# A change to a kernel

A Trainium2 kernel in Tile. Each change is traced through the code before it is run; then its result is given, and at the end why.

## The inputs

From the reference program:

~~~python
D_MODEL = 1024
BATCH = 1
SEQ = 2048
DEPTH = 1
CONV_WIDTH = D_MODEL
CONV_KERNEL = 31
HEAD_DIM = 64
N_Q_HEADS = 16
N_KV_HEADS = 4
GROUP = N_Q_HEADS // N_KV_HEADS
ATTN_WIDTH = N_Q_HEADS * HEAD_DIM
KV_WIDTH = N_KV_HEADS * HEAD_DIM
WINDOW = 128
BLOCK = 128
ROPE_THETA = 10000.0
RMS_EPS = 1e-5
LN_EPS = 1e-5
N_BRANCHES = 2
SECTION_WIDTHS = (
    2 * CONV_WIDTH,
    CONV_WIDTH,
    ATTN_WIDTH,
    KV_WIDTH,
    KV_WIDTH,
    ATTN_WIDTH,
    N_BRANCHES * D_MODEL,
)
SPLIT_POINTS = tuple(int(v) for v in np.cumsum(SECTION_WIDTHS)[:-1])
IN_WIDTH = sum(SECTION_WIDTHS)
kernel_name = "hybrid_conformer_conv_swa_sink_gated_block"
_drawn_inputs = setup_inputs
def setup_inputs(seed: int = 0) -> dict:
    key = jax.random.key(seed)
    ks = jax.random.split(key, 13)
    f32 = jnp.float32
    x = jax.random.normal(ks[0], (BATCH, SEQ, D_MODEL), f32)
    norm_g = 1.0 + 0.02 * jax.random.normal(ks[1], (DEPTH, D_MODEL), f32)
    w_in = jax.random.normal(ks[2], (DEPTH, D_MODEL, IN_WIDTH), f32) * D_MODEL ** -0.5
    conv_dw_w = jax.random.normal(ks[3], (DEPTH, CONV_KERNEL, CONV_WIDTH), f32) * CONV_KERNEL ** -0.5
    conv_dw_b = 0.02 * jax.random.normal(ks[4], (DEPTH, CONV_WIDTH), f32)
    conv_ln_g = 1.0 + 0.02 * jax.random.normal(ks[5], (DEPTH, CONV_WIDTH), f32)
    conv_ln_b = 0.02 * jax.random.normal(ks[6], (DEPTH, CONV_WIDTH), f32)
    w_conv_out = jax.random.normal(ks[7], (DEPTH, CONV_WIDTH, D_MODEL), f32) * CONV_WIDTH ** -0.5
    attn_sinks = 0.5 * jax.random.normal(ks[8], (DEPTH, N_Q_HEADS), f32)
    w_attn_out = jax.random.normal(ks[9], (DEPTH, ATTN_WIDTH, D_MODEL), f32) * ATTN_WIDTH ** -0.5
    w_out = jax.random.normal(ks[10], (DEPTH, D_MODEL, D_MODEL), f32) * D_MODEL ** -0.5
    final_norm_g = 1.0 + 0.02 * jax.random.normal(ks[11], (D_MODEL,), f32)
    return {"x": x, "norm_g": norm_g, "w_in": w_in, "conv_dw_w": conv_dw_w,
            "conv_dw_b": conv_dw_b, "conv_ln_g": conv_ln_g, "conv_ln_b": conv_ln_b,
            "w_conv_out": w_conv_out, "attn_sinks": attn_sinks, "w_attn_out": w_attn_out,
            "w_out": w_out, "final_norm_g": final_norm_g}
def setup_inputs(seed=0):
    import zlib
    import numpy as np
    out = dict(_drawn_inputs(seed))
    spreads = {}
    factors = {'norm_g': 8.0,
     'conv_dw_b': 25.215,
     'conv_ln_g': 108.55,
     'conv_ln_b': 106.38,
     'attn_sinks': 200.0,
     'final_norm_g': 22.616}
    for name, (base, spread) in spreads.items():
        noise = np.random.default_rng([zlib.crc32(name.encode()), seed]).standard_normal(out[name].shape)
        drawn = base * np.exp(spread * noise) if base else spread * noise
        out[name] = __import__('jax').numpy.asarray(drawn.astype(out[name].dtype))
    for name, factor in factors.items():
        out[name] = (out[name] * factor).astype(out[name].dtype)
    return out
~~~

## The kernel

This version passes the check below. Parts that the changes do not touch are left out, as marked.

~~~python
from collections import deque
from contextlib import ExitStack
from itertools import cycle
import numpy as np
import concourse.bass as bass
import concourse.tile as tile
from concourse import mybir
from concourse._compat import with_exitstack
from concourse.masks import make_identity
F32 = mybir.dt.float32
F32R = mybir.dt.float32r
I32 = mybir.dt.int32
# ... lines 13 to 15 left out
P = 128
S = 2048
D = 1024
KC = D // P
T = 1024
NSWEEP = S // T
NB = T // P
TH = 512
TAPS = 31
HALO = TAPS - 1
HD = 64
NH = 16
NKV = 4
# ... lines 29 to 48 stand in the diff
    slots = ctx.enter_context(tc.tile_pool(name="slots", bufs=1))
    stage = ctx.enter_context(tc.tile_pool(name="stage", bufs=3))
    work = ctx.enter_context(tc.tile_pool(name="work", bufs=2))
    mm_ps = ctx.enter_context(tc.tile_pool(name="mm_ps", bufs=3, space=bass.MemoryType.PSUM))
    tp_ps = ctx.enter_context(tc.tile_pool(name="tp_ps", bufs=3, space=bass.MemoryType.PSUM))
# ... lines 54 to 62 stand in the diff
    H = [f"h{i}" for i in range(16)]
    A = [f"a{i}" for i in range(16)]
    C = [f"c{i}" for i in range(8)]
    WIDE = set(C) | {"a14", "a15", "h14", "h15"}
    def slot(tag, shape, dt, name):
        n = int(np.prod(shape[1:]))
        full = HALO + T + 2 if tag in WIDE else 1024
        t = slots.tile([P, full], dt, tag=tag, name=name)
        v = t[:, 0:n]
        if len(shape) == 3:
            v = v.rearrange("p (a b) -> p a b", b=shape[2])
        elif len(shape) == 4:
            v = v.rearrange("p (a b c) -> p a b c", b=shape[2], c=shape[3])
# ... lines 76 to 95 stand in the diff
    causal = const.tile([P, P], F32, name="causal")
    dve.memset(causal, 1.0)
    pool.affine_select(out=causal, in_=causal, pattern=[[-1, P]], compare_op=ALU.is_ge, fill=0.0,
                       base=0, channel_multiplier=1)
    causal_i = causal.bitcast(I32).unsqueeze(1).broadcast_to([P, GQ, P])
    eps = const.tile([P, 2], F32, name="eps_t")
    dve.memset(eps, EPS)
    act.activation(out=eps[:, 1:2], in_=eps[:, 0:1], func=AF.Sqrt)
    eps = eps[:, 0:1]
    sink_bc = const.tile([P, NH], F32, name="sink_bc")
# ... lines 106 to 122 stand in the diff
    def cbias(c):
        return par[:, c, TAPS + 1:TAPS + 2]
    def lng(c):
        return par[:, c, TAPS + 2:TAPS + 3]
    def lnb(c):
        return par[:, c, TAPS + 3:TAPS + 4]
    glu_halo = const.tile([P, KC, HALO], F32, name="glu_halo")
# ... lines 130 to 137 stand in the diff
        bg = deque()
        soon = deque()
        bg_t = 0.0
        every = 2.0
        def spend(self, us):
            self.t += us
            if self.soon:
                self.soon.popleft()()
            while True:
                if self.bg and self.bg_t <= self.t:
                    self.bg.popleft()()
                    self.bg_t += self.every
# ... lines 150 to 156 stand in the diff
                        self.step(c[1], c[2])
                        break
                else:
                    return
        def step(self, chain, ok):
            got = next(chain, None)
            if got is not None:
                self.t += got[0]
# ... lines 165 to 170 stand in the diff
        def finish(self):
            self.finish_bg()
            while self.late:
                self.t = max(self.t, min(c[0] for c in self.late))
                self.spend(0.1)
        def run(self, items):
            held = None
            for item in items:
                item[0]()
                if held is not None:
                    for us in held[1]():
                        self.spend(us)
                held = item
            for us in held[1]():
                self.spend(us)
            self.finish()
    line = Line()
    def split_lo(out_, full, hi, eng):
        eng.tensor_tensor(out=out_, in0=full, in1=f(hi), op=ALU.subtract)
    def load_w(src, name):
        parts = []
        for kh in range(2):
            raw = stage.tile([P, 4, P], F32, tag="raw", name=f"raw_{name}{kh}")
            nc.sync.dma_start(out=raw, in_=src[:, 4 * kh:4 * kh + 4, :])
            hi = stage.tile([P, 4, P], F32R, tag="whi", name=f"whi_{name}{kh}")
            lo = stage.tile([P, 4, P], F32R, tag="wlo", name=f"wlo_{name}{kh}")
            act.copy(hi, raw)
# ... lines 198 to 209 stand in the diff
                    r = rhs(k, half)
                    for i, (a, b) in enumerate(((whi, r[:, 0, :]), (whi, r[:, 1, :]), (wlo, r[:, 0, :]))):
                        pe.matmul(out=ps, lhsT=a, rhs=b, start=(k == 0 and i == 0),
                                  stop=(k == KC - 1 and i == 2))
# ... lines 214 to 220 stand in the diff
    def make_tiles(tags, half, name):
        return [slot(tags[half * 8 + k], [P, 2, TH], F32R, f"{name}{half}_{k}") for k in range(KC)]
    raw_tags = cycle(("raw", "whi", "wlo"))
    def raw_tile(name):
        return stage.tile([P, TH], F32, tag=next(raw_tags), name=name)
    def build_h(s, b, tiles):
        r0 = s * T + b * P
        xt, ss = [], work.tile([P, 2], F32, tag="ss", name=f"ss{s}_{b}")
        for i in range(2):
            xh = raw_tile(f"x{s}_{b}_{i}")
            nc.sync.dma_start(out=xh, in_=x2[r0:r0 + P, i * TH:(i + 1) * TH])
            act.activation(out=t2k(f"sq{s}_{b}_{i}"), in_=xh, func=AF.Square,
                           accum_out=ss[:, i:i + 1])
            xt.append(xh)
        rs = work.tile([P, 2], F32, tag="rs", name=f"rs{s}_{b}")
        dve.tensor_tensor(out=rs[:, 0:1], in0=ss[:, 0:1], in1=ss[:, 1:2], op=ALU.add)
        act.activation(out=rs[:, 1:2], in_=rs[:, 0:1], func=AF.Sqrt, bias=eps, scale=1.0 / D)
        dve.reciprocal(out=rs[:, 0:1], in_=rs[:, 1:2])
        for i in range(2):
            dve.tensor_scalar(out=xt[i], in0=xt[i], scalar1=rs[:, 0:1], scalar2=None, op0=ALU.mult)
        yield 0.0, 8.0
        for i in range(2):
            tp = tp_ps.tile([P, 4, P], F32, tag="tp", name=f"tpx{s}_{b}_{i}")
# ... lines 244 to 248 left out
            c0 = (b % 4) * P
# ... lines 250 to 257 left out
    def build_h_first(half, xs):
        ss = work.tile([P, 2, 4], F32, tag="ss0", name=f"ssf{half}")
        for j in range(4):
            xt = xs[j]
            sq = slot(C[j], [P, D], F32, f"sqf{half}_{j}")
            act.activation(out=sq, in_=xt, func=AF.Square, accum_out=ss[:, 0, j:j + 1])
            act.activation(out=ss[:, 1, j:j + 1], in_=ss[:, 0, j:j + 1], func=AF.Sqrt, bias=eps,
                           scale=1.0 / D)
            dve.reciprocal(out=ss[:, 0, j:j + 1], in_=ss[:, 1, j:j + 1])
            dve.tensor_scalar(out=xt, in0=xt, scalar1=ss[:, 0, j:j + 1], scalar2=None, op0=ALU.mult)
        yield 0.0, 6.0
        if half == 1:
            ht[1] = make_tiles(h_tags[0], 1, "hT0_")
        for k in range(KC):
            tp = tp_ps.tile([P, 4, P], F32, tag="tp", name=f"tpf{half}_{k}")
            for j in range(4):
                pe.transpose(out=tp[:, j, :], in_=xs[j][:, k * P:(k + 1) * P], identity=ident)
            d = ht[half][k].rearrange("p a (j t) -> p a j t", t=P)
            act.activation(out=d[:, 0], in_=tp, func=AF.Copy, scale=g_norm[:, k, :])
            dve.scalar_tensor_tensor(out=d[:, 1], in0=tp, scalar=g_norm[:, k, :], in1=f(d[:, 0]),
                                     op0=ALU.mult, op1=ALU.subtract)
            yield 0.44, 0.8
# ... lines 280 to 282 left out
    def sweep(s):
        AT, HT = a_tags[s], h_tags[s]
# ... lines 285 to 287 left out
        hT = ht if s == 0 else list(ht)
        def h_rhs(k, half):
# ... lines 290 to 293 left out
        def conv_ops(c):
            ops = []
            def first():
# ... lines 297 to 299 left out
            def nxt(j):
                dve.scalar_tensor_tensor(out=cv[c], in0=glu[c][:, j:j + T], scalar=tap(c, j),
                                         in1=cv[c], op0=ALU.mult, op1=ALU.add)
                if j == TAPS - 1:
                    if not conv_done:
                        pool.tensor_copy(out=csum, in_=cv[c])
                    else:
                        pool.tensor_tensor(out=csum, in0=csum, in1=cv[c], op=ALU.add)
                    conv_done.append(c)
                    if len(conv_done) == KC:
                        line.start(ln_chain())
            ops.append(first)
            for j in range(1, TAPS):
                ops.append(lambda j=j: nxt(j))
            return ops
        def glu_items(c):
            def ev_b(half, ps):
                if half == 0:
                    glu[c] = slot(glu_slot[c], [P, HALO + T], F32, f"glu{s}_{c}")
                    pool.tensor_copy(out=glu[c][:, 0:HALO], in_=glu_halo[:, c, :])
                o = HALO + half * TH
                act.activation(out=glu[c][:, o:o + TH], in_=ps, func=AF.Sigmoid)
            def ev_a(half, ps):
                g = glu[c][:, HALO + half * TH:HALO + (half + 1) * TH]
                dve.tensor_tensor(out=g, in0=ps, in1=g, op=ALU.mult)
                if half == 1:
# ... lines 326 to 458 stand in the diff
            dve.scalar_tensor_tensor(out=ngm, in0=mx, scalar=SCALE, in1=nsink[:, hd], op0=ALU.mult,
                                     op1=ALU.min)
            dve.tensor_tensor(out=dlt, in0=sink_bc[:, hd], in1=ngm, op=ALU.add)
            act.activation(out=es, in_=dlt, func=AF.Exp)
            for h in range(GQ):
                act.activation(out=sb[:, h, :], in_=sb[:, h, :], func=AF.Exp, scale=SCALE,
                               bias=ngm[:, h:h + 1], accum_out=den[:, h:h + 1])
# ... lines 466 to 494 stand in the diff
                vv, pp = seq[i // 2]
                pe.matmul(out=ov, lhsT=vv, rhs=pp[:, i % 2], start=(i == 0), stop=(i == nm - 1))
            ovp = ov.rearrange("p (i r) q -> p i r q", r=2)
            for r, own, other in ((0, slice(0, HD), slice(HD, P)), (1, slice(HD, P), slice(0, HD))):
                act.copy(oT[own], ovp[other, :, r, :])
                dve.tensor_tensor(out=oT[own], in0=ovp[own, :, r, :], in1=oT[own], op=ALU.add)
            nc.sync.dma_start(
# ... lines 502 to 509 stand in the diff
            for half in range(2):
                full = src[:, half * TH:(half + 1) * TH]
                hi, lo = (t2k(f"{name}{p}{s}_{half}", F32R) for p in "hl")
                act.copy(hi, full)
                split_lo(lo, full, hi, dve)
                parts.append((hi, lo))
            return parts
        def ln_stats(parts, name):
            st = sc_ps.tile([P, T], F32, tag="sc", name=f"{name}{s}")
            for half in range(2):
                for i in range(2):
                    pe.matmul(out=st[:, half * TH:(half + 1) * TH], lhsT=ones, rhs=parts[half][i],
                              start=(i == 0), stop=(i == 1))
            return st
        def ln_center(c):
            dve.tensor_tensor(out=cv[c], in0=cv[c], in1=ln["mu"], op=ALU.subtract)
            if c == 0:
                ln["v"] = work.tile([P, T], F32, tag="ln0", name=f"vsum{s}", bufs=1)
# ... lines 528 to 541 left out
        def ln_chain():
            parts = ln_parts(csum, "csum")
            yield 0.0, LN_LAT[0]
            st = ln_stats(parts, "lnmu")
            ln["mu"] = slot(AT[15], [P, T], F32, f"mu{s}")
            act.copy(ln["mu"], st)
            line.every = LN_EVERY
            line.bg.extend([lambda c=c: ln_center(c) for c in range(KC)])
            line.bg.append(lambda: line.start(ln_chain2()))
            yield 4 * MM_US, 0.0
        def ln_chain2():
            parts = ln_parts(ln["v"], "vsum")
            yield 0.0, LN_LAT[1]
            st = ln_stats(parts, "lnvar")
            ln["r"] = slot(AT[14], [P, T], F32, f"rstd{s}")
            act.activation(out=ln["r"], in_=st, func=AF.Sqrt, bias=eps)
            work_ops = [lambda i=i: ln_recip(i) for i in range(4)]
            work_ops += [lambda c=c: ln_apply(c) for c in range(KC)]
            work_ops.append(lambda: ln.update(done=True))
            line.bg.extendleft(reversed(work_ops))
            yield 4 * MM_US, 0.0
        gates = [gate_item("ag", C_AGATE, AF.Silu, e) for e in range(KC)]
        gates += [gate_item("cg", C_CGATE, AF.Silu, e) for e in range(KC)]
# ... lines 565 to 588 stand in the diff
            dve.tensor_tensor(out=g, in0=g, in1=other(), op=ALU.mult)
            put_split(dst, g, dve)
        def a_op(e, h):
            aT[h][e] = slot(AT[8 * h + e], [P, 2, TH], F32R, f"aT{s}_{h}_{e}")
            gated(aT[h][e], "ag", e, h, lambda: load_gate("att", e, h))
        a_ops = [lambda e=e, h=h: a_op(e, h) for h in range(2) for e in range(KC)]
        u_ops = [lambda e=e, h=h: gated(uT[h][e], "cg", e, h, lambda: cv[e][:, h * TH:(h + 1) * TH])
                 for e in range(KC) for h in range(2)]
        def tail_chain(ops):
            line.bg.extend(ops)
# ... lines 599 to 605 stand in the diff
            line.bg.extend(u_ops)
        mp = {}
        def ya_item(e, first):
            def ev(half, ps):
                if half == 0:
# ... lines 611 to 617 stand in the diff
            def first_blocks():
                line.finish()
                start_u()
                yield from blocks()
            return prefetch, first_blocks
        mT = []
        def yc_item(e):
            def ev(half, ps):
                if not mT:
                    mT.extend(make_tiles(AT, h, f"mT{s}_") for h in range(2))
                g = load_gate("mc", e, half)
# ... lines 629 to 637 stand in the diff
        for e in range(KC):
            yield yc_item(e)
        gb = work.tile([P, D], F32, tag="ln0", name=f"gb{s}", bufs=1)
        nc.sync.dma_start(out=gb, in_=fin_g.partition_broadcast(P))
        y, yss = {}, {}
        nxt_h = s + 1 < NSWEEP
        if nxt_h:
            ht[:] = [make_tiles(h_tags[s + 1], 0, f"hT{s + 1}_"), None]
        wo = {}
        def load_wo(n, k):
            raw = raw_tile(f"rawo{s}_{n}_{k}")
            nc.sync.dma_start(out=raw, in_=wout[:, k, n * TH:(n + 1) * TH])
            w = slot(C[k], [P, 2, TH], F32R, f"wo{s}_{n}_{k}")
            act.copy(w[:, 0, :], raw)
            split_lo(w[:, 1, :], raw, w[:, 0, :], dve)
            wo[(n, k)] = w
        def finish_block(n, b, ps):
            r0 = s * T + b * P
            ns = slice(n * TH, (n + 1) * TH)
# ... lines 657 to 666 left out
            for i in range(parts):
                cols = slice(i * D // parts, (i + 1) * D // parts)
# ... lines 669 to 671 left out
        def out_item(n, b):
            r0 = s * T + b * P
            def prefetch():
                if n == 0:
                    y[b] = slot(HT[b], [P, T], F32, f"y{s}_{b}")
                    nc.sync.dma_start(out=y[b], in_=x2[r0:r0 + P, :])
                    yss[b] = work.tile([P, 2], F32, tag="yss", name=f"yss{s}_{b}", bufs=NB)
            def blocks():
                ps = mm_ps.tile([P, TH], F32, tag="mm", name=f"o{s}_{n}_{b}")
                c0 = (b % 4) * P
                for k in range(KC):
                    m, w = mT[b // 4][k], wo[(n, k)]
                    for i, (a, r) in enumerate(((m[:, 0], w[:, 0]), (m[:, 0], w[:, 1]), (m[:, 1], w[:, 0]))):
                        pe.matmul(out=ps, lhsT=a[:, c0:c0 + P], rhs=r, start=(k == 0 and i == 0),
                                  stop=(k == KC - 1 and i == 2))
                    if n == 0 and b == NB - 1:
                        load_wo(1, k)
                    if k == KC - 1:
                        finish_block(n, b, ps)
                    yield 3 * MM_US
                if nxt_h:
                    if n == 0 and b % 2 == 1:
                        line.start(build_h(s + 1, b // 2, ht[0]))
                    if n == 1 and 3 <= b < 7:
                        if b == 3:
                            ht[1] = make_tiles(h_tags[s + 1], 1, f"hT{s + 1}_")
                        line.start(build_h(s + 1, b + 1, ht[1]))
            return prefetch, blocks
        line.soon.extend([lambda k=k: load_wo(0, k) for k in range(KC)])
        for n in range(2):
# ... lines 702 to 724 stand in the diff
    with tile.TileContext(nc) as tc:
        with tc.manual_schedule(engines={nc.tensor.engine}):
            hybrid_block(tc, *args)
    r = _run(nc, [arrays], core_ids=[0])
    return r.results[0]["out_0_dram"]
~~~

## The check

Each version is built for the chip and then run in the instruction-level simulator with its race detector on. The run must end, and the outputs must be finite and agree with the reference within bounds. A version can fail by a data race, a semaphore race, a deadlock, NaN or inf, wrong values, a read of memory that it has not written, or a refusal by the build. The simulator fills memory that was never written with NaN and refuses most reads of bytes that still belong to an earlier tile. Tile gives a tile its slot at its first write; tiles of one tag take their slots in the order in which the code first writes them, while other ready work may be reordered; a deadlock over slots is found when the kernel is built.

## Change 1, to the kernel above

~~~diff
--- before.py
+++ after.py
@@ -29,20 +29,22 @@
 GQ = NH // NKV
 C_GLU_A, C_GLU_B, C_CGATE, C_Q, C_K, C_V, C_AGATE, C_MC, C_MA = (
     0, 1024, 2048, 3072, 4096, 4352, 4608, 5632, 6656)
-QKV = GQ * HD + 2 * HD
+HH = HD // 2
+E_Q, E_K = 3072 // P, 4096 // P
+NR = TAPS + 4
 EPS = 1e-5
 NEG = -1e30
-MM_US = 0.216
+MM_US = 0.2275
 LN_LAT = (9.0, 15.0)
 LN_EVERY = 2.4
-G_EVERY = 3
-G_FIRST = 3
+GLU_AFTER = (0, 6, 12, 17, 22, 27, 32, 37)
 CONV_EVERY = 2.2
-LAT = (10.0, 4.0, 15.0, 7.0)
+ATT_EVERY = 13.4
+LAT = (16.0, 12.0)
 SCALE = HD ** -0.5
 @with_exitstack
-def hybrid_block(ctx: ExitStack, tc: tile.TileContext, x, norm_g, w_in, conv_w, conv_b, ln_g, ln_b,
-                 w_conv, sinks, w_attn, w_out, fin_g, cos_t, sin_t, out):
+def hybrid_block(ctx: ExitStack, tc: tile.TileContext, x, par_d, w_in, w_conv, sinks, w_attn, w_out,
+                 fin_g, rope_t, out):
     nc = tc.nc
     pe, act, dve, pool = nc.tensor, nc.scalar, nc.vector, nc.gpsimd
     const = ctx.enter_context(tc.tile_pool(name="const", bufs=1))
@@ -54,9 +56,6 @@
     sc_ps = ctx.enter_context(tc.tile_pool(name="sc_ps", bufs=1, space=bass.MemoryType.PSUM))
     dram = ctx.enter_context(tc.tile_pool(name="dram", bufs=1, space=bass.MemoryType.DRAM))
     x2, out2 = x[0], out[0]
-    win = w_in[0].rearrange("(k p) e -> p k e", p=P)
-    wconv = w_conv[0].rearrange("(k p) e -> p k e", p=P)
-    wattn = w_attn[0].rearrange("(k p) e -> p k e", p=P)
     wout = w_out[0].rearrange("(k p) e -> p k e", p=P)
     def f(ap):
         return ap.bitcast(F32)
@@ -76,20 +75,24 @@
         return v
     def t2k(name, dt=F32):
         return work.tile([P, TH], dt, tag="t2k", name=name, bufs=5)
+    rot = {}
+    def next_of(key, tags):
+        rot.setdefault(key, cycle(range(len(tags))))
+        return tags[next(rot[key])]
     def load_first(half):
         xs = []
         for j in range(4):
             r0 = (4 * half + j) * P
-            xs.append(slot(A[8 + 4 * half + j], [P, D], F32, f"xf{half}_{j}"))
+            xs.append(slot(A[7 * half + j], [P, D], F32, f"xf{half}_{j}"))
             nc.sync.dma_start(out=xs[-1], in_=x2[r0:r0 + P, :])
         return xs
     x_first = load_first(0)
     ident_r = const.tile([P, P], F32R, name="ident_r")
     ident = f(ident_r)
-    ident_0 = slot(A[1], [P, P], F32, "ident_0")
+    ident_0 = slot(A[4], [P, P], F32, "ident_0")
     make_identity(nc, ident_0)
     dve.tensor_copy(out=ident_r, in_=ident_0)
-    ones_0 = slot(A[2], [P, P], F32, "ones_0")
+    ones_0 = slot(A[5], [P, P], F32, "ones_0")
     dve.memset(ones_0, 1.0 / D)
     ones = const.tile([P, P], F32R, name="ones")
     dve.tensor_copy(out=ones, in_=ones_0)
@@ -106,17 +109,8 @@
     nsink = const.tile([P, NH], F32, name="nsink")
     nc.sync.dma_start(out=sink_bc, in_=sinks.partition_broadcast(P).rearrange("p o h -> p (o h)"))
     dve.tensor_scalar(out=nsink, in0=sink_bc, scalar1=-1.0, scalar2=None, op0=ALU.mult)
-    NR = TAPS + 4
-    rows = slot(A[0], [P, D], F32, "rows")
-    nc.sync.dma_start(out=rows[0:TAPS], in_=conv_w[0])
-    for i, r in enumerate((norm_g, conv_b, ln_g, ln_b)):
-        nc.sync.dma_start(out=rows[TAPS + i:TAPS + i + 1], in_=r)
     par = const.tile([P, KC, NR], F32, name="par")
-    tp = tp_ps.tile([P, 512], F32, tag="tp", name="tp_par")
-    for k in range(KC):
-        pe.transpose(out=tp[:, k * NR:(k + 1) * NR], in_=rows[0:NR, k * P:(k + 1) * P],
-                     identity=ident[0:NR, 0:NR])
-    dve.tensor_copy(out=par, in_=tp[:, 0:KC * NR].rearrange("p (k r) -> p k r", r=NR))
+    nc.sync.dma_start(out=par, in_=par_d)
     def tap(c, j):
         return par[:, c, j:j + 1]
     g_norm = par[:, :, TAPS:TAPS + 1]
@@ -130,8 +124,9 @@
     dve.memset(glu_halo, 0.0)
     spill = {n: dram.tile([NSWEEP * KC, P, T], F32, name=f"d_{n}")
              for n in ("att", "ag", "cg", "ma", "mc")}
-    d_kh = dram.tile([NKV, P, 2 * P], F32, name="d_kh")
-    d_vh = dram.tile([NKV, P, 2 * HD], F32, name="d_vh")
+    d_q = dram.tile([2, 2, P, S // P, GQ, P], F32, name="d_q")
+    d_k = dram.tile([2, 2, P, S], F32, name="d_k")
+    v_halo = const.tile([P, NKV, 2, HD], F32R, name="v_halo")
     class Line:
         t = 0.0
         late = []
@@ -150,7 +145,7 @@
                     continue
                 if not self.bg:
                     self.bg_t = max(self.bg_t, self.t)
-                due = [c for c in self.late if c[0] <= self.t]
+                due = sorted((c for c in self.late if c[0] <= self.t), key=lambda c: c[0])
                 for c in due:
                     if c[2]():
                         self.late.remove(c)
@@ -165,6 +160,8 @@
                 self.late.append((self.t + got[1], chain, ok))
         def start(self, chain, ok=lambda: True):
             self.step(chain, ok)
+        def after(self, us, chain):
+            self.late.append((self.t + us, chain, lambda: True))
         def finish_bg(self):
             while self.bg:
                 self.bg.popleft()()
@@ -198,12 +195,12 @@
             split_lo(lo, raw, hi, pool)
             parts.append((hi, lo))
         return lambda k: (parts[k // 4][0][:, k % 4, :], parts[k // 4][1][:, k % 4, :])
-    def project(src, rhs, name, evac):
+    def project(src, rhs, name, evac, halves=(0, 1)):
         got = {}
         def prefetch():
             got["w"] = load_w(src, name)
         def blocks():
-            for half in range(2):
+            for half in halves:
                 ps = mm_ps.tile([P, TH], F32, tag="mm", name=f"mm_{name}{half}")
                 for k in range(KC):
                     whi, wlo = got["w"](k)
@@ -214,7 +211,9 @@
                     if k == KC - 1:
                         evac(half, ps)
                     yield 3 * MM_US
-        return prefetch, blocks
+        def by_halves():
+            return [project(src, rhs, f"{name}{h}", evac, (h,)) for h in range(2)]
+        return prefetch, blocks, by_halves
     def put_split(dst, src32, lo_eng):
         act.copy(dst[:, 0, :], src32)
         split_lo(dst[:, 1, :], src32, dst[:, 0, :], lo_eng)
@@ -326,133 +325,119 @@
                     if s + 1 < NSWEEP:
                         pool.tensor_copy(out=glu_halo[:, c, :], in_=glu[c][:, T:T + HALO])
                     line.bg.extend(conv_ops(c))
-            return [project(win[:, :, C_GLU_B + c * P:C_GLU_B + (c + 1) * P], h_rhs, f"gb{s}_{c}", ev_b),
-                    project(win[:, :, C_GLU_A + c * P:C_GLU_A + (c + 1) * P], h_rhs, f"ga{s}_{c}", ev_a)]
+            return [project(w_in[C_GLU_B // P + c], h_rhs, f"gb{s}_{c}", ev_b),
+                    project(w_in[C_GLU_A // P + c], h_rhs, f"ga{s}_{c}", ev_a)]
         def gate_item(kind, col, func, e):
             def ev(half, ps):
                 g = t2k(f"{kind}{s}_{e}_{half}")
                 act.activation(out=g, in_=ps, func=func)
                 nc.sync.dma_start(out=spill[kind][s * KC + e, :, half * TH:(half + 1) * TH], in_=g)
-            return project(win[:, :, col + e * P:col + (e + 1) * P], h_rhs, f"{kind}{s}_{e}", ev)
+            return project(w_in[col // P + e], h_rhs, f"{kind}{s}_{e}", ev)
         def load_gate(kind, e, half):
             g = t2k(f"l{kind}{s}_{e}_{half}")
             nc.sync.dma_start(out=g, in_=spill[kind][s * KC + e, :, half * TH:(half + 1) * TH])
             return g
-        wq, kt, vt = {}, {}, {}
-        def load_qkv(g):
-            tiles, wq[g] = {}, []
-            def load(k):
-                kp, j = divmod(k, 2)
-                if j == 0:
-                    tiles["hi"] = slot(AT[2 * kp], [P, 2, QKV], F32R, f"wqh{s}_{g}_{kp}")
-                    tiles["lo"] = slot(AT[2 * kp + 1], [P, 2, QKV], F32R, f"wql{s}_{g}_{kp}")
-                hi, lo = tiles["hi"][:, j, :], tiles["lo"][:, j, :]
-                if s == g == 0:
-                    raw = slot(H[8 + k], [P, QKV], F32, f"rawq{s}_{g}_{k}")
-                else:
-                    raw = stage.tile([P, QKV], F32, tag="raw", name=f"rawq{s}_{g}_{k}")
-                nc.sync.dma_start(out=raw[:, 0:GQ * HD],
-                                  in_=win[:, k, C_Q + g * GQ * HD:C_Q + (g + 1) * GQ * HD])
-                kv = win[:, k, C_K:C_K + 2 * NKV * HD].rearrange("p (a b) -> p a b", a=2)
-                nc.sync.dma_start(out=raw[:, GQ * HD:QKV].rearrange("p (a b) -> p a b", a=2),
-                                  in_=kv[:, :, g * HD:(g + 1) * HD])
-                act.copy(hi, raw)
-                split_lo(lo, raw, hi, pool)
-                wq[g].append((hi, lo))
-            return [lambda k=k: load(k) for k in range(KC)]
-        done = {}
-        def unit_item(g, b):
-            got = {}
-            def prefetch():
-                blk = s * NB + b
-                cs = work.tile([P, 2, HD], F32, tag="cs", name=f"cs{s}_{g}_{b}", bufs=2)
-                nc.sync.dma_start(out=cs[:, 0, :], in_=cos_t[blk * P:(blk + 1) * P, :])
-                nc.sync.dma_start(out=cs[:, 1, :], in_=sin_t[blk * P:(blk + 1) * P, :])
-                got["cs"] = cs
-            def blocks():
-                ps = mm_ps.tile([P, TH], F32, tag="mm", name=f"qkv{s}_{g}_{b}")
-                c0 = (b % 4) * P
-                for k in range(KC):
-                    hk = hT[b // 4][k]
-                    whi, wlo = wq[g][k]
-                    for i, (a, w) in enumerate(((hk[:, 0], whi), (hk[:, 0], wlo), (hk[:, 1], whi))):
-                        pe.matmul(out=ps[:, 0:QKV], lhsT=a[:, c0:c0 + P], rhs=w,
-                                  start=(k == 0 and i == 0), stop=(k == KC - 1 and i == 2))
-                    if k == KC - 1:
-                        n = g * NB + b
-                        done[n] = 0
-                        line.start(attention(g, b, got["cs"], ps),
-                                   lambda: n == 0 or done[n - 1] > min(done[n] + 1, 4))
-                    yield 3 * MM_US * QKV / TH
-            return prefetch, blocks
-        def attention(g, b, cs, ps):
+        cs = {}
+        def load_rope():
+            for half in range(2):
+                cs[half] = slot(AT[11 + half], [P, 2, TH], F32, f"cs{s}_{half}")
+                t0 = s * T + half * TH
+                nc.sync.dma_start(out=cs[half], in_=rope_t[:, :, t0:t0 + TH])
+        def rope_items(name, e, store):
+            first = {}
+            def ev_a(half, ps):
+                t = first[half] = slot(AT[4 + half], [P, 2, TH], F32, f"ra{s}_{name}_{half}")
+                dve.tensor_tensor(out=t[:, 0, :], in0=ps, in1=cs[half][:, 0, :], op=ALU.mult)
+                dve.tensor_tensor(out=t[:, 1, :], in0=ps, in1=cs[half][:, 1, :], op=ALU.mult)
+            def ev_b(half, ps):
+                a = first[half]
+                b = slot(AT[6], [P, 2, TH], F32, f"rb{s}_{name}_{half}")
+                dve.tensor_tensor(out=b[:, 1, :], in0=ps, in1=cs[half][:, 1, :], op=ALU.mult)
+                dve.tensor_tensor(out=b[:, 0, :], in0=ps, in1=cs[half][:, 0, :], op=ALU.mult)
+                pool.tensor_tensor(out=a[:, 0, :], in0=a[:, 0, :], in1=b[:, 1, :], op=ALU.subtract)
+                pool.tensor_tensor(out=a[:, 1, :], in0=a[:, 1, :], in1=b[:, 0, :], op=ALU.add)
+                for i in range(2):
+                    hl = slot(next_of("hl", AT[7:11]), [P, 2, TH], F32R, f"hl{s}_{name}_{half}_{i}")
+                    put_split(hl, a[:, i, :], dve)
+                    store(i, half, f(hl))
+            return [project(w_in[e], h_rhs, f"{name}a{s}", ev_a),
+                    project(w_in[e + 1], h_rhs, f"{name}b{s}", ev_b)]
+        def store_k(i, half, hl):
+            t0 = s * T + half * TH
+            nc.sync.dma_start(out=d_k[:, i, :, t0:t0 + TH].rearrange("a p t -> p a t"), in_=hl)
+        def store_q(r):
+            def store(i, half, hl):
+                b0 = s * NB + 4 * half
+                for a in range(2):
+                    nc.sync.dma_start(out=d_q[a, i, :, b0:b0 + 4, r, :],
+                                      in_=hl[:, a, :].rearrange("p (b t) -> p b t", t=P))
+            return store
+        vt = {}
+        def v_item(i):
+            def chain(half, vs):
+                yield 0.0, 3.0
+                tp = tp_ps.tile([P, 4, P], F32, tag="tp", name=f"tpv{s}_{i}_{half}")
+                for j in range(4):
+                    pe.transpose(out=tp[:, j, :], in_=vs[:, j * P:(j + 1) * P], identity=ident)
+                for j in range(2):
+                    bp = 2 * half + j
+                    if i == 0:
+                        vt[bp] = slot(AT[bp], [P, 2, NKV, 2 * HD], F32R, f"vt{s}_{bp}")
+                    src = tp[:, 2 * j:2 * j + 2, :].rearrange("p b (g d) -> p b g d", d=HD)
+                    hi, lo = (vt[bp][:, :, 2 * i:2 * i + 2, a * HD:(a + 1) * HD] for a in range(2))
+                    act.copy(hi, src)
+                    split_lo(lo, src, hi, dve)
+                yield 0.44, 0.0
+            def ev(half, ps):
+                vs = t2k(f"vs{s}_{i}_{half}")
+                act.copy(vs, ps)
+                line.start(chain(half, vs))
+            return project(w_in[C_V // P + i], h_rhs, f"v{i}{s}", ev)
+        def v_of(g, b):
+            if b < 0:
+                return v_halo[:, g]
+            return vt[b // 2][:, b % 2, g, :]
+        done, qk = {}, {}
+        def load_qk(n):
+            if n >= NKV * NB:
+                return
+            g, b = divmod(n, NB)
+            blk = s * NB + b
+            t = slot(next_of("qk", AT[11:14]), [P, 2, 4 * P], F32R, f"qk{s}_{n}")
+            q, k = t[:, 0, :].rearrange("p (r t) -> p r t", t=P), t[:, 1, :].rearrange("p (a t) -> p a t", a=2)
+            qk[n] = (q, k)
+            fs = slice(g * HH, (g + 1) * HH)
+            for i in range(4):
+                nc.sync.dma_start(out=f(q[i * HH:(i + 1) * HH]), in_=d_q[i // 2, i % 2, fs, blk, :, :])
+            k0 = max(blk - 1, 0) * P
+            nk = (blk + 1) * P - k0
+            for i in range(4):
+                nc.sync.dma_start(out=f(k[i * HH:(i + 1) * HH, :, 2 * P - nk:]),
+                                  in_=d_k[:, i % 2, fs, k0:k0 + nk].rearrange("a p t -> p a t"))
+        def attention(n):
+            g, b = divmod(n, NB)
             u = f"{s}_{g}_{b}"
-            n = g * NB + b
             blk = s * NB + b
-            cur = b % 2
             first = blk == 0
-            nqk = GQ + 1
-            pv = ps[:, 0:nqk * HD].rearrange("p (h d) -> p h d", d=HD)
-            ra = t2k(f"ra{u}")[:, 0:nqk * HD].rearrange("p (h d) -> p h d", d=HD)
-            rb = t2k(f"rb{u}")[:, 0:nqk * HD].rearrange("p (h d) -> p h d", d=HD)
-            hh = HD // 2
-            dve.tensor_tensor(out=ra, in0=pv, in1=cs[:, 0:1, :].broadcast_to([P, nqk, HD]), op=ALU.mult)
-            pw = pv.rearrange("p h (a d) -> p h a d", d=hh)
-            dve.tensor_tensor(out=rb.rearrange("p h (a d) -> p h a d", d=hh), in0=pw[:, :, ::-1, :],
-                              in1=cs[:, 1:2, :].rearrange("p o (a d) -> p o a d", d=hh).broadcast_to(
-                                  [P, nqk, 2, hh]), op=ALU.mult)
-            v = work.tile([P, 2, HD], F32R, tag="vn", name=f"vn{u}", bufs=4)
-            vt[(g, b)] = v
-            vps = ps[:, nqk * HD:QKV]
-            act.copy(v[:, 0, :], vps)
-            split_lo(v[:, 1, :], vps, v[:, 0, :], dve)
-            pool.tensor_tensor(out=ra, in0=ra, in1=rb, op=ALU.add)
-            sq = slot(AT[8 + cur], [P, 1024], F32R, f"sq{u}")
-            qhl = sq[:, 0:512].rearrange("p (h a d) -> p h a d", a=2, d=HD)
-            khl = sq[:, 512:768].rearrange("p (a r d) -> p a r d", a=2, d=HD)
-            kr = ra[:, GQ:GQ + 1, :].broadcast_to([P, 2, HD])
-            act.copy(qhl[:, :, 0, :], ra[:, 0:GQ, :])
-            act.copy(khl[:, 0], kr)
-            split_lo(qhl[:, :, 1, :], ra[:, 0:GQ, :], qhl[:, :, 0, :], dve)
-            split_lo(khl[:, 1], kr, khl[:, 0], dve)
-            done[n] = 1
-            yield 0.0, LAT[0]
-            if b == 0:
-                kt[g] = work.tile([P, 2, 2, P], F32R, tag="kT", name=f"kT{s}_{g}", bufs=1)
-                if s > 0:
-                    nc.sync.dma_start(out=f(kt[g][:, :, 1, :]), in_=d_kh[g].rearrange("p (a b) -> p a b", b=P))
-            tq = tp_ps.tile([P, GQ, P], F32R, tag="tp", name=f"tq{u}")
-            for h in range(GQ):
-                pe.transpose(out=tq[:, h, :], in_=sq[:, h * P:(h + 1) * P], identity=ident_r)
-            tk = tp_ps.tile([P, GQ, P], F32R, tag="tp", name=f"tk{u}")
-            for i in range(2):
-                pe.transpose(out=tk[:, i, :], in_=sq[:, 512 + i * P:512 + (i + 1) * P], identity=ident_r)
-            qT = work.tile([P, GQ, P], F32R, tag="qT", name=f"qT{u}")
-            kT = kt[g]
-            act.copy(qT, f(tq))
-            dve.tensor_copy(out=kT[:, :, cur, :], in_=f(tk[:, 0:2, :]))
-            if b == NB - 1 and s + 1 < NSWEEP:
-                nc.sync.dma_start(out=d_kh[g].rearrange("p (a b) -> p a b", b=P), in_=f(kT[:, :, cur, :]))
-                nc.sync.dma_start(out=d_vh[g].rearrange("p (a b) -> p a b", b=HD), in_=f(v))
-            done[n] = 2
-            yield 0.34, LAT[1]
+            q, k = qk.pop(n)
+            load_qk(n + 1)
             sc = sc_ps.tile([P, GQ, 2, P], F32, tag="sc", name=f"sc{u}")
             for h in range(GQ):
                 for j in range(2):
                     if first:
-                        o, r = sc[:, h, cur, :], kT[:, j, cur, :]
+                        o, r = sc[:, h, 1, :], k[:, j, P:]
                     else:
-                        o, r = sc[:, h], kT[:, j]
-                    pe.matmul(out=o, lhsT=qT[:, h, :], rhs=r, start=(j == 0), stop=(j == 1))
-            ss = slot(AT[10 + cur], [P, 1024], F32, f"ss{u}")
+                        o, r = sc[:, h], k[:, j]
+                    pe.matmul(out=o, lhsT=q[:, h, :], rhs=r, start=(j == 0), stop=(j == 1))
+            ss = slot(next_of("ss", AT[4:7]), [P, 1024], F32, f"ss{u}")
             sb = ss[:, 0:512].rearrange("p (h q) -> p h q", q=P)
             oT = ss[:, 512:768].rearrange("p (a q) -> p a q", q=P)
             if first:
                 pool.memset(sb, NEG)
             else:
-                act.copy(sb, sc[:, :, 1 - cur, :])
-            dve.copy_predicated(out=sb, mask=causal_i, data=sc[:, :, cur, :])
-            st = work.tile([P, 6, GQ], F32, tag="st", name=f"st{u}")
+                act.copy(sb, sc[:, :, 0, :])
+            dve.copy_predicated(out=sb, mask=causal_i, data=sc[:, :, 1, :])
+            st = work.tile([P, 6, GQ], F32, tag="st", name=f"st{u}", bufs=3)
             mx, ngm, es, den, rinv, dlt = (st[:, i, :] for i in range(6))
             hd = slice(g * GQ, (g + 1) * GQ)
             dve.tensor_reduce(out=mx, in_=sb, axis=AX.X, op=ALU.max, negate=True)
@@ -466,29 +451,24 @@
             dve.tensor_tensor(out=den, in0=den, in1=es, op=ALU.add)
             dve.reciprocal(out=rinv, in_=den)
             pool.tensor_tensor(out=sb, in0=sb, in1=rinv.unsqueeze(2).broadcast_to([P, GQ, P]), op=ALU.mult)
-            done[n] = 3
-            yield 0.87, LAT[2]
-            if b == 0 and s > 0:
-                vt[(g, -1)] = work.tile([P, 2, HD], F32R, tag="vnh", name=f"vnh{s}_{g}", bufs=1)
-                nc.sync.dma_start(out=f(vt[(g, -1)]), in_=d_vh[g].rearrange("p (a b) -> p a b", b=HD))
+            yield 0.96, LAT[0]
             tpp = tp_ps.tile([P, GQ, P], F32, tag="tp", name=f"tpp{u}")
             for h in range(GQ):
                 pe.transpose(out=tpp[:, h, :], in_=sb[:, h, :], identity=ident)
-            pt = slot(AT[12], [P, 2, GQ, P], F32R, f"pt{u}")
+            pt = slot(next_of("pt", AT[7:9]), [P, 2, GQ, P], F32R, f"pt{u}")
             act.copy(pt[:, 0], tpp)
             split_lo(pt[:, 1], tpp, pt[:, 0], dve)
             if first:
-                seq = [(v, pt)]
+                seq = [(v_of(g, b), pt)]
             else:
-                pc = slot(AT[13], [P, 2, GQ, P], F32R, f"pc{u}")
+                pc = slot(next_of("pc", AT[9:11]), [P, 2, GQ, P], F32R, f"pc{u}")
                 for i in range(2):
                     pool.affine_select(out=pc[:, i], in_=f(pt[:, i]), pattern=[[0, GQ], [1, P]],
                                        compare_op=ALU.is_ge, fill=0.0, base=0, channel_multiplier=-1)
                     pool.affine_select(out=pt[:, i], in_=f(pt[:, i]), pattern=[[0, GQ], [-1, P]],
                                        compare_op=ALU.is_gt, fill=0.0, base=0, channel_multiplier=1)
-                seq = [(v, pc), (vt[(g, b - 1)], pt)]
-            done[n] = 4
-            yield 0.44, LAT[3]
+                seq = [(v_of(g, b), pc), (v_of(g, b - 1), pt)]
+            yield 0.44, LAT[1]
             ov = tp_ps.tile([P, GQ, P], F32, tag="tp", name=f"ov{u}")
             nm = 2 * len(seq)
             for i in range(nm):
@@ -502,8 +482,15 @@
                 out=spill["att"][s * KC + 2 * g:s * KC + 2 * g + 2, :, b * P:(b + 1) * P].rearrange(
                     "c p q -> p c q"),
                 in_=oT)
-            done[n] = 6
+            done[n] = True
+            if n == NKV * NB - 1 and s + 1 < NSWEEP:
+                pool.tensor_copy(out=v_halo, in_=f(vt[NB // 2 - 1][:, 1]).rearrange(
+                    "p g (a d) -> p g a d", d=HD))
             yield nm * MM_US, 0.0
+        def start_attention():
+            load_qk(0)
+            for n in range(NKV * NB):
+                line.after(8.0 + n * ATT_EVERY, attention(n))
         ln = {}
         def ln_parts(src, name):
             parts = []
@@ -565,24 +552,29 @@
         gates += [gate_item("ma", C_MA, AF.Sigmoid, e) for e in range(KC)]
         gates += [gate_item("mc", C_MC, AF.Sigmoid, e) for e in range(KC)]
         line.every = CONV_EVERY
-        nglu = 0
-        for i in range(NKV * NB):
-            g, b = divmod(i, NB)
-            if b == 0:
-                todo = load_qkv(g)
-                if i == 0 and s == 0:
-                    for load in todo:
-                        load()
-                    line.start(build_h_first(1, load_first(1)))
-                else:
-                    line.soon.extend(todo)
-                    yield gates.pop(0)
-            yield unit_item(g, b)
-            if i >= G_EVERY * nglu + G_FIRST and nglu < KC:
-                yield from glu_items(nglu)
-                nglu += 1
-            elif i > 2:
-                yield gates.pop(0)
+        others = rope_items("k", E_K, store_k) + [v_item(i) for i in range(2)]
+        for r in range(GQ):
+            others += rope_items(f"q{r}_", E_Q + 2 * r, store_q(r))
+        nqkv = len(others)
+        others += gates
+        glu_after = list(GLU_AFTER)
+        load_rope()
+        if s == 0:
+            early = glu_items(0) + others[:1]
+            line.start(build_h_first(1, load_first(1)))
+            for half in range(2):
+                for item in early:
+                    yield item[2]()[half]
+            glu_after.pop(0)
+        for i, item in enumerate(others):
+            if glu_after and i == glu_after[0]:
+                glu_after.pop(0)
+                items = glu_items(KC - 1 - len(glu_after))
+                yield from items
+            if s or i:
+                yield item
+            if i == nqkv:
+                start_attention()
         aT, uT = [[None] * KC, [None] * KC], []
         def gated(dst, kind, e, half, other):
             g = load_gate(kind, e, half)
@@ -599,7 +591,7 @@
             return
             yield
         def start_tail():
-            line.late.append((line.t, tail_chain(a_ops[:14]), lambda: done[NKV * NB - 1] == 6))
+            line.late.append((line.t, tail_chain(a_ops[:14]), lambda: NKV * NB - 1 in done))
             line.late.append((line.t, tail_chain(a_ops[14:]), lambda: "done" in ln))
         def start_u():
             uT.extend(make_tiles(HT, h, f"uT{s}_") for h in range(2))
@@ -611,7 +603,7 @@
                     mp[e] = slot(C[e], [P, T], F32, f"mp{s}_{e}")
                 g = load_gate("ma", e, half)
                 dve.tensor_tensor(out=mp[e][:, half * TH:(half + 1) * TH], in0=ps, in1=g, op=ALU.mult)
-            prefetch, blocks = project(wattn[:, :, e * P:(e + 1) * P], lambda k, half: aT[half][k],
+            prefetch, blocks, _ = project(w_attn[e], lambda k, half: aT[half][k],
                                        f"ya{s}_{e}", ev)
             if not first:
                 return prefetch, blocks
@@ -629,9 +621,8 @@
                 dve.tensor_tensor(out=g, in0=ps, in1=g, op=ALU.mult)
                 pool.tensor_tensor(out=g, in0=g, in1=mp[e][:, half * TH:(half + 1) * TH], op=ALU.add)
                 put_split(mT[half][e], g, dve)
-            return project(wconv[:, :, e * P:(e + 1) * P], lambda k, half: uT[half][k], f"yc{s}_{e}", ev)
+            return project(w_conv[e], lambda k, half: uT[half][k], f"yc{s}_{e}", ev)
         start_tail()
-        yield from gates
         yield ya_item(0, True)
         for e in range(1, KC):
             yield ya_item(e, False)
@@ -702,23 +693,43 @@
             for b in range(NB):
                 yield out_item(n, b)
     line.run(program())
-_INS = ["x", "norm_g", "w_in", "conv_dw_w", "conv_dw_b", "conv_ln_g", "conv_ln_b", "w_conv_out",
-        "attn_sinks", "w_attn_out", "w_out", "final_norm_g"]
+def tiles_of(w, cols):
+    return np.ascontiguousarray(w[:, cols].reshape(KC, P, -1, P).transpose(2, 1, 0, 3))
+def columns():
+    cols = np.arange(7680)
+    half = np.arange(HH)
+    q = [C_Q + (g * GQ + r) * HD + i * HH + half for r in range(GQ) for i in range(2) for g in range(NKV)]
+    k = [C_K + g * HD + i * HH + half for i in range(2) for g in range(NKV)]
+    cols[C_Q:C_K], cols[C_K:C_V] = np.concatenate(q), np.concatenate(k)
+    return cols
 def rope_tables():
     inv = (10000.0 ** (-np.arange(0, HD, 2, dtype=np.float32) / np.float32(HD)).astype(np.float64))
     inv = inv.astype(np.float32)
     ang = (np.arange(S, dtype=np.float32)[:, None] * inv[None, :]).astype(np.float32)
     c = np.cos(ang.astype(np.float64)).astype(np.float32)
     n = np.sin(ang.astype(np.float64)).astype(np.float32)
-    return np.ascontiguousarray(np.concatenate([c, c], 1)), np.ascontiguousarray(np.concatenate([-n, n], 1))
+    return np.ascontiguousarray(np.tile(np.stack([c.T, n.T], 1), (NKV, 1, 1)))
 def kernel(**inputs):
     import concourse.bacc as _bacc
     from concourse.bass_utils import run_bass_kernel_spmd as _run
     nc = _bacc.Bacc("TRN2", target_bir_lowering=False, num_devices=1)
+    a = {n: np.asarray(v) for n, v in inputs.items()}
+    rows = np.concatenate([a["conv_dw_w"][0], a["norm_g"], a["conv_dw_b"], a["conv_ln_g"], a["conv_ln_b"]])
+    allc = np.arange(D)
+    given = [
+        ("x", a["x"]),
+        ("par", rows.reshape(NR, KC, P).transpose(2, 1, 0)),
+        ("w_in", tiles_of(a["w_in"][0], columns())),
+        ("w_conv_out", tiles_of(a["w_conv_out"][0], allc)),
+        ("attn_sinks", a["attn_sinks"]),
+        ("w_attn_out", tiles_of(a["w_attn_out"][0], allc)),
+        ("w_out", a["w_out"]),
+        ("final_norm_g", a["final_norm_g"]),
+        ("rope", rope_tables()),
+    ]
     arrays, args = {}, []
-    cos_t, sin_t = rope_tables()
-    given = [(n, np.ascontiguousarray(inputs[n])) for n in _INS] + [("cos", cos_t), ("sin", sin_t)]
     for name, a in given:
+        a = np.ascontiguousarray(a)
         arrays[f"in_{name}_dram"] = a
         args.append(nc.dram_tensor(f"in_{name}_dram", a.shape, F32, kind="ExternalInput").ap())
     args.append(nc.dram_tensor("out_0_dram", (1, S, D), F32, kind="ExternalOutput").ap())
~~~

### Trace

1. Hunks, in order.
   - Constants: `HH`, `E_Q`, `E_K`, `NR`, new pacing numbers.
   - Signature takes `par_d`, tiled weights, `rope_t`.
   - Prologue: `load_first` moves to `A[7 * half + j]`, `ident_0`/`ones_0` to `A[4]`/`A[5]`; `par` comes by one DMA.
   - DRAM `d_q`, `d_k` and const `v_halo` replace `d_kh`, `d_vh`.
   - `Line` sorts due chains and gains `after`; `project` gains `by_halves`.
   - QKV becomes projected items with RoPE on transposed data (tags AT[4..12]), `v_item` (AT[0..3]) and `load_qk` (AT[11..13]).
   - Attention has three steps, with ss on AT[4..6], pt on AT[7..8], pc on AT[9..10].
   - The item loop is new; the tail gates on `NKV * NB - 1 in done`.
   - Host packing is new.

2. Host packing. `tiles_of` gives [e, p, k, col], as `src[:, 4 * kh:4 * kh + 4, :]` requires. `columns()` has 7680 entries, and the section widths sum to 7680. Q section r,i lists g=0..3 with 32 features each, so `E_Q + 2 * r` is i=0 and the next is i=1. K: `E_K`=32 and 33; V: 4352/128=34 and 35. `par` has 31+4=35 rows in the order `TAPS`, norm, bias, gain, offset, which the accessors expect. The argument order matches the signature. Closed.

3. RoPE. `rope_t` is [32,2,2048] tiled four times to [128,2,2048], so partition g*32+d holds cos and sin of d. `ev_a` keeps a·cos and a·sin; `ev_b` makes b[:,1]=b·sin and b[:,0]=b·cos; Pool forms a·cos−b·sin and a·sin+b·cos. This is the usual rotation. Pool touches only SBUF tiles, in line with the Trainium skill's PSUM page, which gives GpSimd no PSUM access. Each DVE multiply has one PSUM input, the other being `cs` in SBUF.

4. Is the Q/K reload consistent? `d_k[:, i, :, t0:...]` stores hi and lo in axis 0 and the feature half in axis 1. `load_qk` fills q partitions 0-31 hi/i0, 32-63 hi/i1, 64-95 lo/i0, 96-127 lo/i1; k repeats i0,i1,i0,i1, with hi/lo along a. For j=0,1 the contraction of 128 gives (qhi+qlo)·khi and then ·klo: the full product. For blk=0, k0=0 and nk=128, so only columns 128..255 are written, and only `k[:, j, P:]` is read. For blk=8 in sweep 1, k0=7*128 and nk=256, previous block then current; `sc[:, :, 0, :]` and `sc[:, :, 1, :]` agree. The halo in sweep 1 comes from DRAM written in sweep 0.

5. Matmul shapes. `o, r = sc[:, h], k[:, j]` pairs an output [128,2,128] with rhs [128,256]. Both have 256 contiguous elements; the output spans 1 KiB inside one bank, as heads 0,1 fill bank one and 2,3 bank two. Would a builder refuse the different rank? The ov product mixes a [P,2,HD] stationary operand (`v_halo[:, g]`) with a 2-D one likewise. No printed rule decides it; a small doubt stays open.

6. V. `vs` is [128 features, 512 tokens]; four transposes give tokens on partitions, and `src` is [128,2,2,64]. It lands in `vt[bp][:, :, 2 * i:2 * i + 2, ...]`, hi then lo. The i=0 call creates the tile and i=1 fills heads 2,3. All four heads are written before any attention, because the v items are items 2 and 3 and the chain waits 3 us. `v_halo` is written at the last attention of sweep 0 and read at sweep 1, b=0; at blk=0 the `first` branch skips it.

7. Early halves: is `ht[1]` written before half 1 reads it? Each spend is 3*0.2275=0.6825. Half 0 of gb0, ga0 and ka is 24 spends. The chain of `build_h_first(1)` is due at 6.0, so it runs at spend 9 (6.14). Each step adds 0.44 and waits 0.8, so it recurs every second spend: k=0..7 at spends 9,11,...,23. All eight come before spend 24, hence before half 1. `ht[1]` is set at spend 9, and `hT = ht` is the same list in sweep 0. The body of `h_rhs` is left out.

8. The item loop. `others` has 2+2+8=12 entries, then 32 gates: 44. In sweep 0, `glu_after.pop(0)` leaves 7; at i=6 the pop leaves 6, giving `glu_items(1)`; at i=37 it leaves 0, giving 7. Sweep 1 starts with `glu_items(0)` at i=0. Item 0 is skipped only in sweep 0, where `early` emitted both its halves. At i=12, glu items precede the gate, and control returns past `yield item` after the last q item's blocks have been traced. So `load_qk(0)` comes after every store into `d_q` and `d_k`, and Tile orders DRAM tiles by their accesses.

9. Slot lifetimes. A[0..3] holds x then vt; A[7..10] holds the second x half then hl; the x tiles end in step 7, before kb's first hl. AT[4], AT[5] hold ra through item 11, then ss; AT[11], AT[12] hold cs through item 11, then qk. Attention n traces its first step near 8+13.4n, the second about 17 us later, the third about 13 later, near +30. ss has three tags: n+3 starts at +40.2. pt has two: n+2's second step is 26.8 after n's, whose last read is 12.4 after. qk of n+3 is loaded in the first step of n+2, after n's only reads.

10. Can the trace order invert when steps lag? `sorted(... key=lambda c: c[0])` takes the oldest, and `spend` drains all due chains. `finish` advances t to the minimum due time. `qk.pop(n)` therefore follows step n-1, which calls `load_qk(n)`; n=31 calls with 32 and returns.

11. At the sweep edge `load_rope()` is traced while `out_item(1, 7)` is still held. If AT[11] names an mT tile, could the DMA and the matmuls wait on each other? The DMA waits for matmuls that read only mT and wo, neither depending on `cs`, so there is no cycle. The mapping `a_tags` is left out.

12. PE is on a manual schedule with sc at one buffer of two banks. Each sc tile is evacuated by ACT, DVE or both without any later PE work, so the next writer is released. tp has three buffers, each evacuated within its own step. Conv: 31*2.2=68 us per channel against at least seven items of 10.9 us, so glu tiles do not pile up.

13. Tail: `a_ops[:14]` writes AT[0..13] only after `done[31]`, and the `v_halo` copy is traced in the same step as that mark. The removed gate yields are inside `others`. SBUF shrinks by the removed kT, qT, vn, vnh and cs tags and grows by 2 KiB for `v_halo` and by a third `st` buffer.

14. Weighing: no step reached a failure. The riskiest access is half 1 reading `ht[1]` in the early split, closed by the count of spends 9 to 23 before 24, with `yield 0.44, 0.8`. The remaining doubts are the rank mismatch in the score matmul and the unseen tag maps. The forecast is that the version passes.

Verdict before the run: it passes the check (chance of passing: 76 in 100).

### Result

The version passed the check. It also gave the right result on a Trainium2 chip.

## Why change 1 passed

A near version deadlocked:

~~~text
DeadlockException: Deadlock detected!
Tile glu0_6_5056 (needed by I-5057, InstTensorCopy from kernel.py::318) is waiting for a slot of tag 'c7' of pool 'slots' (bufs=1); all of that tag's slots are held by glu0_0_289.
Tile xf1_0_211 (needed by I-212, InstDMACopy from kernel.py::87) is waiting for a slot of tag 'a12' of pool 'slots' (bufs=1); all of that tag's slots are held by cs0_1_209.
Tile glu0_4_3327 (needed by I-3328, InstTensorCopy from kernel.py::318) is waiting for a slot of tag 'a14' of pool 'slots' (bufs=1); all of that tag's slots are held by xf1_2_215.
[cut]
~~~

From that version to this one:

~~~diff
--- before.py
+++ after.py
@@ -84,5 +84,5 @@
         for j in range(4):
             r0 = (4 * half + j) * P
-            xs.append(slot(A[8 + 4 * half + j], [P, D], F32, f"xf{half}_{j}"))
+            xs.append(slot(A[7 * half + j], [P, D], F32, f"xf{half}_{j}"))
             nc.sync.dma_start(out=xs[-1], in_=x2[r0:r0 + P, :])
         return xs
@@ -90,8 +90,8 @@
     ident_r = const.tile([P, P], F32R, name="ident_r")
     ident = f(ident_r)
-    ident_0 = slot(A[1], [P, P], F32, "ident_0")
+    ident_0 = slot(A[4], [P, P], F32, "ident_0")
     make_identity(nc, ident_0)
     dve.tensor_copy(out=ident_r, in_=ident_0)
-    ones_0 = slot(A[2], [P, P], F32, "ones_0")
+    ones_0 = slot(A[5], [P, P], F32, "ones_0")
     dve.memset(ones_0, 1.0 / D)
     ones = const.tile([P, P], F32R, name="ones")
~~~

The easiest place to break is slot sharing on the `a` tags before sweep 0 has its second half. `load_rope()` is written before `load_first(1)`, and `cs[half] = slot(AT[11 + half], ...)` stays live until the last RoPE evacuation.

In the near version `A[8 + 4 * half + j]` puts `xf1_0` on `a12`. The message says `xf1_0` waits there for `cs0_1`. From the code, `cs0_1` is released only after the half 1 RoPE products. Those need `ht[1]`, which the transposes of `xf1` fill, so the wait closes a cycle. `glu0_4` on `a14` behind `xf1_2`, and `glu0_6` on `c7` behind `glu0_0`, are likely downstream of it.

`A[7 * half + j]` places the halves on A[0..3] and A[7..10], clear of AT[11] and AT[12]. The later `hl` tiles on AT[7..10] come after the x transposes. With x on A[0..3], `ident_0` had to leave A[1]: there it would wait for `xf0_1`, whose transposes need `ident` (not run). A[4] avoids that.

The rule, from the task's statement on slots and the message: on a single-slot tag (bufs=1), a tile waits at its first write until its tag's holder is released.

The trace in hindsight. The outcome follows most nearly from step 9, which lists A[7..10] for the second x half and AT[11], AT[12] for `cs`, and from step 7, whose count recomputes: spends 9 to 23 of 0.6825 before spend 24. Yet no step asked whether `xf1` and `cs` could share a tag, the one fault the near run shows, and step 14 ranked the `ht[1]` timing as riskiest instead. Step 11 rested on the left-out `a_tags`, step 7 on the left-out `h_rhs`; the message's `cs0_1` on `a12` indicates AT[12] is A[12] in sweep 0. The result settles step 5's doubt on operand ranks and step 11's doubt on the sweep edge.

To carry over. When a change moves prologue loads or long-lived tables onto shared single-slot tags, list each tag's holders in first-write order. Then check that no waiting tile feeds the work that must release its holder.
